# A change to a kernel

A Trainium2 kernel in Tile. Each change is traced through the code before it is run; then its result is given, and at the end why.

## The inputs

From the reference program:

~~~python
D_MODEL = 2048
BATCH = 1
SEQ = 512
DEPTH = 1
CTX_LEN = 256
GRID_W = 64
N_DIR = 2
D_MIX = D_MODEL
SSD_WIDTH = D_MIX // 2
GDN_WIDTH = D_MIX - SSD_WIDTH
SSD_HEAD_DIM = 64
SSD_HEADS = SSD_WIDTH // SSD_HEAD_DIM
SSD_GROUPS = 2
SSD_HEADS_PER_GROUP = SSD_HEADS // SSD_GROUPS
SSD_STATE = 128
SSD_CONV_DIM = SSD_WIDTH + 2 * SSD_GROUPS * SSD_STATE
GDN_HEAD_DIM = 128
GDN_HEADS = GDN_WIDTH // GDN_HEAD_DIM
GDN_CONV_DIM = 3 * GDN_WIDTH
CONV_K = 5
CHUNK = 128
EPS = 1e-6
OFF_XBC = D_MIX
OFF_DT = OFF_XBC + SSD_CONV_DIM
OFF_QKV = OFF_DT + N_DIR * SSD_HEADS
OFF_BETA = OFF_QKV + GDN_CONV_DIM
OFF_ALPHA = OFF_BETA + N_DIR * GDN_HEADS
IN_DIM = OFF_ALPHA + N_DIR * GDN_HEADS
DEPTH_2 = 2
PLE_DIM = 256
N_EVEN = (DEPTH_2 + 1) // 2
N_ODD = DEPTH_2 // 2
CHUNK_2 = 64
CONV_W = 4
A_DK = 128
A_WIDTH = D_MODEL // 2
A_HEADS = A_WIDTH // A_DK
A_DV = A_WIDTH // A_HEADS
A_QK = A_HEADS * A_DK
B_WIDTH = D_MODEL // 2
B_BLOCK = 128
B_BLOCKS = B_WIDTH // B_BLOCK
LRU_C = 8.0
def setup_inputs(seed=0):
    out = dict(first_inputs(seed))
    for name, value in second_inputs(seed + 1).items():
        if name != "x":
            out[name + "_2"] = value
    return out
def setup_inputs(seed=0):
    import zlib
    import numpy as np
    out = dict(_drawn_inputs(seed))
    spreads = {}
    factors = {'ctx': 3.457,
     'c_ctx': 4.806,
     'b_ada': 4.068,
     'post_norm_w': 3.183,
     'conv_ssd_b': 6.318,
     'ssd_d': 4.496,
     'ssd_norm_w': 3.596,
     'gdn_norm_w': 6.105,
     'e_norm_2': 4.794,
     'a_lb_logits_2': 8.0,
     'a_norm_2': 8.0,
     'b_conv_b_2': 3.45,
     'b_b_r_2': 8.0,
     'b_b_i_2': 5.551,
     'o_norm_2': 6.565,
     'c_conv_b_2': 200.0,
     'c_b_i_2': 64.0,
     'c_norm_2': 30.631,
     'ple_norm_2': 39.088,
     'final_norm_2': 20.534}
    for name, (base, spread) in spreads.items():
        noise = np.random.default_rng([zlib.crc32(name.encode()), seed]).standard_normal(out[name].shape)
        drawn = base * np.exp(spread * noise) if base else spread * noise
        out[name] = jnp.asarray(drawn.astype(out[name].dtype))
    for name, factor in factors.items():
        out[name] = (out[name] * factor).astype(out[name].dtype)
    return out
~~~

## The kernel

This version passes the check below. Parts that the changes do not touch are left out, as marked.

~~~python
import numpy as np
import concourse.bass as bass
import concourse.tile as tile
from concourse import mybir
from concourse.masks import make_identity
F32 = mybir.dt.float32
F32R = mybir.dt.float32r
AF = mybir.ActivationFunctionType
ALU = mybir.AluOpType
PSUM = bass.MemoryType.PSUM
DRAM = bass.MemoryType.DRAM
P = 128
EPS = 1e-6
FEED = dict(f0=20, q1=12, q2=8, q3=9, q4=9, ks=7, vn=7, sc=7, qk=8, so=4)
MUL, ADD, SUB, MAX, MIN = ALU.mult, ALU.add, ALU.subtract, ALU.max, ALU.min
# ... lines 16 to 61 left out
    sc = np.zeros((96, 4), f32)
# ... lines 63 to 110 left out
class Prog:
# ... lines 112 to 117 left out
    def consts(self):
# ... lines 119 to 130 left out
        for m, s in ((self.mU, 1), (self.mL, -1)):
            nc.gpsimd.memset(m, 1.0)
            nc.gpsimd.affine_select(out=m, in_=m, pattern=[[s, P]], compare_op=ALU.is_ge,
                                    fill=0.0, base=0, channel_multiplier=-s)
# ... lines 135 to 137 left out
    def gemm_steps(self, blocks, kc=16):
        nc, wp = self.nc, self.wp
# ... lines 140 to 144 left out
        for q in (self.order if kc == 16 else range(kc // qk)):
            sp = []
            for b in blocks:
                m = b["src"].shape[2]
                with self.tc.high_priority():
                    r = wp.tile([P, qk, m], F32, tag="wr", name="wr", bufs=self.wr_bufs)
                    nc.sync.dma_start(r, b["src"][:, q * qk:(q + 1) * qk, :])
                    hi = wp.tile([P, qk, m], F32R, tag="wh", name="wh", bufs=self.w_bufs)
                    lo = wp.tile([P, qk, m], F32R, tag="wl", name="wl", bufs=self.w_bufs)
                    nc.scalar.activation(out=hi, in_=r, func=AF.Copy)
                    nc.vector.tensor_tensor(out=lo, in0=r, in1=hi.bitcast(F32), op=SUB)
# ... lines 156 to 173 left out
    def gemm_tokens(self, src, done):
        nc, wp = self.nc, self.wp
        n = src.shape[2]
        ps = [self.pm.tile([P, 512], F32, tag="mm", name="mm") for _ in range(4)]
        ks = [4 * q + k for q in self.order for k in range(4)]
        for k0 in range(0, 16, 512 // n):
            kn = ks[k0:k0 + 512 // n]
            with self.tc.high_priority():
# ... lines 182 to 184 left out
                nc.scalar.activation(out=hi, in_=r, func=AF.Copy)
                nc.vector.tensor_tensor(out=lo, in0=r, in1=hi.bitcast(F32), op=SUB)
# ... lines 187 to 211 left out
        ps = self.pm.tile([P, 512], F32, tag="mm", name="mm")
        return dict(src=src, acts=[(hi, lo, ps[:m, :], id(ps))], done=done)
    def sc(self, name="sc"):
        return self.pq.tile([P, 512], F32, tag="sc", name=name)
    def split(self, raw, hi, lo, scale=None):
        nc = self.nc
        if scale is None:
            nc.scalar.activation(out=hi, in_=raw, func=AF.Copy)
            nc.vector.tensor_tensor(out=lo, in0=raw, in1=hi.bitcast(F32), op=SUB)
        else:
            nc.scalar.activation(out=hi, in_=raw, func=AF.Identity, scale=scale)
            nc.vector.scalar_tensor_tensor(out=lo, in0=raw, scalar=scale, in1=hi.bitcast(F32),
                                           op0=MUL, op1=SUB)
    def rsqrt_rows(self, acc, n, out, tmp):
        nc = self.nc
        N = acc.shape[-1]
        ps = self.sc("rs")
        nc.tensor.matmul(ps[:, :N], self.ones, acc, start=True, stop=True)
        v, tmp = tmp[0][:, :N], tmp[1][:, :N]
        nc.vector.tensor_scalar(out=v, in0=ps[:, :N], scalar1=1.0 / n, scalar2=EPS, op0=MUL, op1=ADD)
        self.tc.keep_in_program_order(nc.scalar.preload_act_table_set("natural_log_exp_and_others"))
        nc.scalar.activation(out=tmp, in_=v, func=AF.Ln)
        nc.scalar.activation(out=out, in_=tmp, func=AF.Exp, scale=-0.5)
        nc.scalar.activation(out=tmp, in_=out, func=AF.Square)
        nc.vector.scalar_tensor_tensor(out=tmp, in0=v, scalar=-0.5, in1=tmp, op0=MUL, op1=MUL)
        nc.vector.scalar_tensor_tensor(out=out, in0=tmp, scalar=1.5, in1=out, op0=ADD, op1=MUL)
    def transposes(self, ps, dst, srcs):
        nc = self.nc
        o = 0
        for s in srcs:
            a, b = s.shape
            nc.tensor.transpose(ps[:b, o:o + a], s, self.ident[:a, :a])
            o += a
    def startup(self):
        nc, D = self.nc, self.D
        self.xh, self.xl, self.ch, self.cl = [], [], [], []
        with self.tc.tile_pool(name="st", bufs=2, side="right") as st:
# ... lines 249 to 256 left out
            c4 = st.tile([P, 16, 4], F32R, name="c4", bufs=1)
            nc.scalar.activation(out=c4[:, :, 0:2], in_=cc, func=AF.Copy)
            nc.vector.tensor_tensor(out=c4[:, :, 2:4], in0=cc, in1=c4[:, :, 0:2].bitcast(F32), op=SUB)
# ... lines 260 to 262 left out
            def modulation(k):
                pr = self.sc("pr")
                for q in range(8):
# ... lines 266 to 269 left out
                    nc.scalar.activation(out=wh, in_=w, func=AF.Copy)
                    (nc.gpsimd if q % 4 == 3 else nc.vector).tensor_tensor(out=wl, in0=w, in1=wh.bitcast(F32), op=SUB)
                    for j in range(2):
                        for i, x in enumerate((wl, wh)):
                            nc.tensor.matmul(pr[0:4, 0:256], c4[:, 2 * q + j, :], x[:, j, :],
                                             start=(q + j + i == 0), stop=(q + j + i == 9))
                row = st.tile([4, 256], F32, name="row")
                nc.scalar.activation(out=row, in_=pr[0:4, 0:256], func=AF.Copy)
# ... lines 278 to 315 left out
            for s in (slice(256, 768), slice(0, 256)):
                tmp = [st.tile([P, 768], F32, name="sq")[:, 0:512] for i in range(2)]
                self.rsqrt_rows(acc[:, s], 2048, R[:, s], tmp)
# ... lines 319 to 341 left out
    def conv5(self, ps, is_lat, taps, bias, out, th):
# ... lines 343 to 351 left out
        nc.scalar.activation(out=pad[:, :, 2:n + 2], in_=pv, func=AF.Copy)
# ... lines 353 to 363 left out
        ps = self.pm.tile([P, 512], F32, tag="mm", name="mm")
        if share is None:
            pc, o = self.pm.tile([P, 512], F32, tag="mm", name="mmc"), 0
# ... lines 367 to 386 left out
    def small_done(self, ps, pc):
        nc, b1 = self.nc, self.b1
        with self.tc.tile_pool(name="sm", bufs=1, side="right") as st:
# ... lines 390 to 414 left out
            totb = tot.unsqueeze(2).to_broadcast([96, 6, P])
            v3 = lambda q: q.rearrange("p (c n) -> p c n", c=6)
            nc.vector.tensor_tensor(out=v3(x), in0=totb, in1=v3(a), op=SUB)
# ... lines 418 to 422 left out
            nc.vector.tensor_tensor(out=v3(de), in0=totb, in1=v3(a), op=SUB)
# ... lines 424 to 438 left out
            for src, s1, s2, g0 in ((a, self.AAs, self.AAg, 64), (sp, self.dts, self.beg, 32),
                                    (de, self.DEs, self.DEg, 64), (ea, self.EAs, self.EAg, 64)):
                for c0, c1 in ((0, 4), (4, 6)):
# ... lines 442 to 446 left out
                    nc.scalar.activation(out=s1[:, c0:c1], in_=qv[:, :, 0:32], func=AF.Copy)
                    nc.scalar.activation(out=s2[:, c0:c1], in_=qv[:, :, g0:g0 + 16], func=AF.Copy)
# ... lines 449 to 466 left out
    def to_tm(self, dst, lat, ctx, eng="act"):
        nc = self.nc
        for src, c0, n in ((ctx, 0, 2), (lat, 2, 4)):
# ... lines 470 to 472 left out
            nc.scalar.activation(out=dst[:, c0:c0 + n, :], in_=qv, func=AF.Copy)
    def ssd_cb(self):
# ... lines 475 to 482 left out
        for o, m in ((self.cbU, self.mU), (self.cbL, self.mL)):
            nc.vector.tensor_tensor(out=o, in0=qv, in1=m.unsqueeze(1).to_broadcast([P, 4, P]), op=MUL)
    def ssd_unit(self, u, xt):
        nc, sp = self.nc, self.sp
        h0 = 4 * u
        bc = lambda ap: ap.unsqueeze(2).to_broadcast([P, 4, 64])
# ... lines 489 to 492 left out
        for d in (1, 0):
# ... lines 494 to 496 left out
            for i, c in enumerate(order):
# ... lines 498 to 506 left out
                if i < 5:
# ... lines 508 to 513 left out
                    if H is None:
                        nc.scalar.activation(out=Hn, in_=ps[:, 0:256], func=AF.Copy)
# ... lines 516 to 520 left out
        for b in range(2):
# ... lines 522 to 524 left out
            nc.scalar.activation(out=o, in_=q, func=AF.Copy)
            nc.sync.dma_start(self.yr[2 * u + b], o)
    def ssd_diag(self, u, c, xt, y, yo, e, drow):
# ... lines 528 to 536 left out
        for r in range(4):
            f, b = h0 + r, 16 + h0 + r
            nc.vector.tensor_scalar(out=Rf[:, r], in0=Rf[:, r], scalar1=self.AAs[:, c, f:f + 1],
                                    scalar2=None, op0=SUB)
            nc.scalar.activation(out=Z[:, r], in_=self.cbL[:, c - 2], func=AF.Copy, scale=self.dts[:, c, b:b + 1])
            nc.vector.scalar_tensor_tensor(out=Rf[:, r], in0=Rb[:, r], scalar=self.AAs[:, c, b:b + 1],
                                           in1=Rf[:, r], op0=SUB, op1=MIN)
# ... lines 544 to 558 left out
    def gdn_prep(self, h):
# ... lines 560 to 569 left out
        for c in range(6):
            s = slice(c * P, (c + 1) * P)
            nc.gpsimd.tensor_scalar(out=E[:, s], in0=E[:, s], scalar1=self.AAg[:, c, h:h + 1],
                                    scalar2=None, op0=SUB)
            nc.vector.scalar_tensor_tensor(out=E[:, s], in0=Rb[:, s], scalar=self.AAg[:, c, 8 + h:9 + h],
                                           in1=E[:, s], op0=SUB, op1=MIN)
# ... lines 576 to 580 left out
        for c0, n in ((0, 4), (4, 2)):
            q = self.sc("kT")
            self.transposes(q, None, [kf[:, (c0 + i) * P:(c0 + i + 1) * P] for i in range(n)])
            nc.scalar.activation(out=kt[:, c0:c0 + n], in_=v6(q[:, :n * P]), func=AF.Copy)
# ... lines 585 to 597 left out
        for c0, n in ((0, 4), (4, 2)):
            q = self.sc("vT")
            self.transposes(q, None, [vf[:, (c0 + i) * P:(c0 + i + 1) * P] for i in range(n)])
            nc.vector.tensor_tensor(out=vt[:, c0:c0 + n], in0=v6(q[:, :n * P]),
                                    in1=ss[:, c0:c0 + n].unsqueeze(2).to_broadcast([P, n, P]), op=MUL)
# ... lines 603 to 614 left out
        for b in range(4):
            r = slice(32 * b, 32 * b + 32)
            nc.scalar.activation(out=Xc[r], in_=Xv[r, :, r], func=AF.Copy)
        xs = []
        for d in range(2):
            x = g.tile([P, 6, 32], F32, name=f"Xs{d}", bufs=1)
            nc.vector.tensor_tensor(out=x, in0=Xc, in1=self.Dg[:, h, d].unsqueeze(2).to_broadcast([P, 6, 32]),
# ... lines 622 to 627 left out
    def gdn_solve(self, h, g, eng):
# ... lines 629 to 636 left out
        for j in range(31):
            a, b = 31 - j, j + 1
            o = t[:, :a * b].rearrange("p (a b) -> p a b", b=b)
            eng.tensor_tensor(out=o, in0=T[:, j + 1:, j:j + 1].to_broadcast([n, a, b]),
                              in1=T[:, j:j + 1, 0:b].to_broadcast([n, a, b]), op=MUL)
            eng.tensor_tensor(out=T[:, j + 1:, 0:b], in0=T[:, j + 1:, 0:b], in1=o, op=SUB)
        nc.gpsimd.affine_select(out=T, in_=T, pattern=[[1, 32], [-1, 32]], compare_op=ALU.is_gt, fill=0.0,
                                base=0, channel_multiplier=0)
# ... lines 645 to 735 left out
    def gdn_load(self, h):
# ... lines 737 to 754 left out
        for b in range(4):
            nc.scalar.activation(out=W[0][R[b], :, R[b]], in_=(WB if b == 2 else WF)[R[b]], func=AF.Copy)
            nc.scalar.activation(out=W[1][R[b], :, R[b]], in_=WB[R[b]], func=AF.Copy)
        r1 = g.tile([P, 6, 32], F32, name="r1")
        r2 = g.tile([P, 6, 32], F32, name="r2")
        for b in range(4):
            nc.gpsimd.tensor_tensor(out=self.X32[R[b], :, R[b ^ 1]], in0=X[R[b], :, R[b ^ 1]],
                                    in1=D[b & 1][R[b]].unsqueeze(2).to_broadcast([32, 6, 32]), op=MUL)
        for a in range(2):
            nc.gpsimd.tensor_tensor(out=self.X64[H[a], :, H[1 - a]], in0=X[H[a], :, H[1 - a]],
                                    in1=D[a][H[a]].unsqueeze(2).to_broadcast([64, 6, 64]), op=MUL)
# ... lines 766 to 770 left out
        nc.scalar.activation(out=t1[R[0], :, 0:32], in_=ZF[R[0]], func=AF.Copy)
        nc.scalar.activation(out=t1[R[1], :, 32:64], in_=ZF[R[1]], func=AF.Copy)
        nc.scalar.activation(out=t1[R[2], :, 0:32], in_=ZB[R[2]], func=AF.Copy)
        nc.scalar.activation(out=t1[R[3], :, 32:64], in_=ZB[R[3]], func=AF.Copy)
        return dict(kf=kf, kt=kt, vt=vt, W=W, WF=WF, r1=r1, r2=r2)
    def gdn_merge(self, hd):
# ... lines 777 to 788 left out
        for b in range(4):
            nc.scalar.activation(out=self.X32[R[b], :, R[b ^ 1]], in_=q1[R[b]], func=AF.Copy)
        self.feed(FEED["q1"])
        fb = prod(32, W[0], qc)
        nc.scalar.activation(out=W[0][R[2], :, R[2]], in_=WF[R[2]], func=AF.Copy)
# ... lines 794 to 801 left out
        for a in range(2):
            nc.scalar.activation(out=self.X64[H[a], :, H[1 - a]], in_=q3[H[a]], func=AF.Copy)
        t2 = g.tile([P, 6, 64], F32, name="t2")
        nc.scalar.activation(out=t2[H[0]], in_=W[1][H[0], :, H[0]], func=AF.Copy)
        nc.scalar.activation(out=t2[H[1]], in_=W[0][H[1], :, H[1]], func=AF.Copy)
# ... lines 807 to 811 left out
    def load(self, pool, name, shape, src, bufs=1):
# ... lines 813 to 815 left out
    def gdn_step(self, h, hd, cs, S, last=False):
# ... lines 817 to 831 left out
        for d, c in enumerate(cs):
# ... lines 833 to 838 left out
            if c >= 2:
                vns[d] = g.tile([P, P], F32, name="vn", bufs=2)
                nc.scalar.activation(out=vns[d], in_=q[:, 0:P], func=AF.Copy, scale=self.Dg[:, h, d, c:c + 1])
# ... lines 842 to 845 left out
        for d, c in enumerate(cs):
# ... lines 847 to 849 left out
            if S[d] is None:
                nc.scalar.activation(out=Sn[d], in_=q[:, 0:P], func=AF.Copy)
# ... lines 852 to 861 left out
    def gdn_lat(self, h, hd, qf):
# ... lines 863 to 870 left out
        for y, m in ((g.tile([P, 512], F32, name="Yf"), self.mU), (E, self.mL)):
            nc.gpsimd.tensor_tensor(out=y.rearrange("p (c n) -> p c n", n=P), in0=E.rearrange("p (c n) -> p c n", n=P),
                                    in1=m.unsqueeze(1).to_broadcast([P, 4, P]), op=MUL)
# ... lines 874 to 892 left out
        for i in range(4):
            cs = 2 + i, 5 - i
            vn, Sn = self.gdn_step(h, hd, cs, S, last=(i == 3))
            for d, c in enumerate(cs):
# ... lines 897 to 899 left out
                if i < 2:
                    nc.scalar.activation(out=o[:, c - 2], in_=q[:, 0:P], func=AF.Copy)
# ... lines 902 to 1064 left out
    def merge(self):
# ... lines 1066 to 1069 left out
        with tc.tile_pool(name="mp", bufs=1, side="right") as g:
# ... lines 1071 to 1085 left out
            def done(m, ps):
                mg[m] = g.tile([P, 512], F32, name="mg", bufs=16)
                nc.scalar.activation(out=mg[m], in_=ps, func=AF.Copy)
# ... lines 1089 to 1093 left out
                nc.sync.dma_start(t, D["xT"][4 * q:4 * q + 4].rearrange("k p n -> p k n"))
                xr += [t[:, k] for k in range(4)]
            self.stage(D["w_out"], 16, done)
            self.rsqrt_rows(acc, 2048, acc, self.sqtmp(g))
            self.nple = 8
            a2 = self.R
            self.acts()
            for k in range(16):
                nc.vector.scalar_tensor_tensor(out=mg[k], in0=mg[k], scalar=gp[:, k:k + 1], in1=acc, op0=MUL, op1=MUL)
                nc.vector.tensor_tensor(out=mg[k], in0=mg[k], in1=xr[k], op=ADD)
                nc.sync.dma_start(self.h1D[k], mg[k])
                self.act(k, mg[k], self.v("e_norm", k))
                self.squares(g, k, mg[k], a2, nc.gpsimd)
                if k == 3:
                    for m in range(self.nple):
                        self.ple(0, m, g)
            self.norm_rows(a2, self.sqtmp(g))
    def ple_in(self, g, n):
        self.ph, self.pl = [], []
        for k in range(2 * n):
            r = self.load(g, "pr", [P, 512], self.D["pT"][k // 2, k % 2])
            hi = g.tile([P, 512], F32R, name="phi", bufs=2 * n)
            lo = g.tile([P, 512], F32R, name="plo", bufs=2 * n)
            self.split(r, hi, lo)
            self.ph.append(hi)
            self.pl.append(lo)
    def ple(self, i, m, g):
        nc = self.nc
        acc = self.pacc[i]
        def done(ps):
            t = g.tile([P, 512], F32, name="plt", bufs=2)
            nc.scalar.activation(out=t, in_=ps, func=AF.Copy)
            nc.sync.dma_start(self.plD[i][m], t)
            self.squares(g, m, t, acc, nc.gpsimd, "psq")
        self.gemm([dict(src=self.D["plew"][i, m], done=done,
                        acts=[(h, l, ps, id(ps)) for h, l, ps in
                              [(self.ph[2 * i:], self.pl[2 * i:], self.sc("pl"))]])], kc=2)
        if m == 15:
            self.rsqrt_rows(acc, 2048, self.rpl[i], self.sqtmp(g))
    def norm_rows(self, acc, tmp):
        nc = self.nc
        self.rsqrt_rows(acc, 2048, self.R, tmp)
        nc.vector.tensor_scalar(out=self.Rh, in0=self.R, scalar1=0.5, scalar2=None, op0=MUL)
    def columns(self, Rc):
        q = self.sc("Rc")
        for c in range(4):
            self.nc.tensor.matmul(q[:, c:c + 1], self.R[:, c * P:(c + 1) * P], self.ident[:, 0:1], start=True, stop=True)
        self.nc.vector.tensor_copy(Rc, q[:, 0:4])
    def scaled(self, pool, ps, rows, tag, bufs=2):
        t = pool.tile([P, 512], F32, tag=tag, name=tag, bufs=bufs)
        self.nc.vector.tensor_tensor(out=t, in0=ps, in1=rows, op=MUL)
        return t
    def silu_rows(self, pool, ps, tag, bufs=2, out=None):
        nc = self.nc
        zh = self.scaled(pool, ps, self.Rh, "zh")
        o = out if out is not None else pool.tile([P, 512], F32, tag=tag, name=tag, bufs=bufs)
        nc.scalar.activation(out=o, in_=zh, func=AF.Tanh)
        nc.vector.scalar_tensor_tensor(out=o, in0=o, scalar=1.0, in1=zh, op0=ADD, op1=MUL)
        return o
    def conv4(self, ps, taps, bias, out):
        nc = self.nc
        pad = self.pad4[self.np4 % 2]
        self.np4 += 1
        nc.vector.tensor_tensor(out=pad[:, 3:515], in0=ps, in1=self.R, op=MUL)
        nc.vector.tensor_scalar(out=out, in0=pad[:, 3:515], scalar1=taps[3], scalar2=bias, op0=MUL, op1=ADD)
        for j in range(3):
            nc.vector.scalar_tensor_tensor(out=out, in0=pad[:, j:j + 512], scalar=taps[j], in1=out, op0=MUL, op1=ADD)
    def pads4(self, pool):
        self.pad4 = [pool.tile([P, 515], F32, name=f"pad4{i}") for i in range(2)]
        self.np4 = 0
        for p in self.pad4:
            self.nc.gpsimd.memset(p[:, 0:3], 0.0)
    def even(self):
        nc, tc, D = self.nc, self.tc, self.D
        self.yF = self.dr.tile([16, P, 512], F32, name="yF2")
        with tc.tile_pool(name="ep", bufs=1, side="right") as g:
            self.g = g
            self.pads4(g)
            self.rm = g.tile([P, 512], F32, name="rm")
            nc.gpsimd.memset(self.rm, 1.0)
# ... lines 1174 to 1180 stand in the diff
                v = tmp.rearrange("p (b n) -> p b n", n=m)
                nc.gpsimd.memset(tmp, 1.0)
                nc.gpsimd.affine_select(out=v, in_=v, pattern=[[-2 * m, nb], [0, m]], compare_op=ALU.is_ge,
                                        fill=0.0, base=0, channel_multiplier=1)
                nc.gpsimd.affine_select(out=v, in_=v, pattern=[[2 * m, nb], [0, m]], compare_op=ALU.is_ge,
# ... lines 1186 to 1191 stand in the diff
            lb, kc, t0, t1 = c("lb"), c("kc"), c("lt0"), c("lt1")
            l0, l1 = self.v("lb0", 0, 8), self.v("lb1", 0, 8)
            nc.vector.tensor_tensor(out=t0, in0=l0, in1=l1, op=MAX)
            nc.vector.tensor_tensor(out=lb, in0=l0, in1=t0, op=SUB)
            nc.vector.tensor_tensor(out=t1, in0=l1, in1=t0, op=SUB)
            nc.scalar.activation(out=lb, in_=lb, func=AF.Exp)
            nc.scalar.activation(out=t1, in_=t1, func=AF.Exp)
            nc.vector.tensor_tensor(out=t0, in0=lb, in1=t1, op=ADD)
            nc.vector.reciprocal(out=t0, in_=t0)
            nc.vector.tensor_tensor(out=lb, in0=lb, in1=t0, op=MUL)
            nc.vector.tensor_tensor(out=t1, in0=t1, in1=t0, op=MUL)
            nc.vector.tensor_scalar(out=kc, in0=t1, scalar1=0.5, scalar2=None, op0=MUL)
            cn, hr, hi = c("cn"), c("hr"), c("hi")
            lam = self.v("lam", 0, 8)
            nc.vector.scalar_tensor_tensor(out=t0, in0=lam, scalar=-1.0, in1=lam, op0=MUL, op1=MAX)
            nc.scalar.activation(out=t0, in_=t0, func=AF.Exp, scale=-1.0)
            nc.scalar.activation(out=t0, in_=t0, func=AF.Ln, bias=self.ones[:, 0:1])
            nc.vector.tensor_scalar(out=cn, in0=lam, scalar1=-1.0, scalar2=0.0, op0=MUL, op1=MAX)
            nc.vector.tensor_tensor(out=cn, in0=cn, in1=t0, op=ADD)
            nc.vector.tensor_scalar(out=cn, in0=cn, scalar1=-4.0, scalar2=None, op0=MUL)
            nc.vector.tensor_scalar(out=hr, in0=self.v("bbr", 0, 8), scalar1=0.5, scalar2=None, op0=MUL)
            nc.vector.tensor_scalar(out=hi, in0=self.v("bbi", 0, 8), scalar1=0.5, scalar2=None, op0=MUL)
            bT = [None] * 8
            kT = [None] * 8
            def fa_done(h, ps):
                f = self.scaled(g, ps, self.Rh, "zh")
                b = bT[h] = g.tile([P, 512], F32, name="b", bufs=8)
                k = kT[h] = g.tile([P, 512], F32, name="k", bufs=8)
                nc.scalar.activation(out=f, in_=f, func=AF.Tanh)
                nc.vector.tensor_scalar(out=b, in0=f, scalar1=1.0, scalar2=kc[:, h:h + 1], op0=ADD, op1=MUL)
                nc.vector.tensor_scalar(out=k, in0=b, scalar1=-1.0, scalar2=t1[:, h:h + 1], op0=MUL, op1=ADD)
                if h % 4 == 3:
                    for j in range(h - 3, h + 1):
                        nc.scalar.activation(out=bT[j], in_=bT[j], func=AF.Ln, bias=lb[:, j:j + 1])
                    for j in range(h - 3, h + 1):
                        nc.vector.tensor_tensor_scan(out=bT[j], data0=self.rm, data1=bT[j], initial=0.0,
                                                     op0=MUL, op1=ADD)
            self.stage(D["e_in"][8:16], 8, fa_done)
            one = lambda j, done: self.gemm([self.lat(D["e_in"][j], self.xh, self.xl, done)])
            self.hsD = self.dr.tile([8, P, 512], F32, name="hsD")
            pend = []
            def xb_done(n):
                def f(ps):
                    xc = g.tile([P, 512], F32, tag="e", name="xc", bufs=2)
                    self.conv4(ps, [self.v(f"bc{i}", n) for i in range(4)], self.v("bcb", n), xc)
                    a = g.tile([P, 512], F32, name="a", bufs=2)
                    gx = g.tile([P, 512], F32, name="gx", bufs=2)
                    wr = self.load(g, "wr_", [P, P], D["bwr"][n])
                    wi = self.load(g, "wi_", [P, P], D["bwi"][n])
                    q = self.sc("rg")
                    nc.tensor.matmul(q, wr, xc, start=True, stop=True)
                    nc.scalar.activation(out=a, in_=q, func=AF.Tanh, scale=0.5, bias=hr[:, n:n + 1])
                    q = self.sc("rg")
                    nc.tensor.matmul(q, wi, xc, start=True, stop=True)
                    nc.scalar.activation(out=gx, in_=q, func=AF.Tanh, scale=0.5, bias=hi[:, n:n + 1])
                    nc.vector.scalar_tensor_tensor(out=gx, in0=gx, scalar=1.0, in1=xc, op0=ADD, op1=MUL)
                    nc.vector.tensor_scalar(out=a, in0=a, scalar1=1.0, scalar2=cn[:, n:n + 1], op0=ADD, op1=MUL)
                    nc.scalar.activation(out=xc, in_=a, func=AF.Tanh)
                    nc.scalar.activation(out=a, in_=a, func=AF.Exp)
                    u = g.tile([P, 512], F32, tag="qk2", name="u", bufs=2)
                    nc.scalar.activation(out=u, in_=a, func=AF.Square)
                    nc.vector.scalar_tensor_tensor(out=u, in0=u, scalar=1.0, in1=xc, op0=ADD, op1=MUL)
                    pend.append((n, a, gx, u))
                    if n % 2:
                        for _, _, _, u in pend:
                            nc.scalar.activation(out=u, in_=u, func=AF.Sqrt, scale=-1.0)
                        for j, a, gx, u in pend:
                            nc.vector.scalar_tensor_tensor(out=u, in0=gx, scalar=0.5, in1=u, op0=MUL, op1=MUL)
                            nc.vector.tensor_tensor_scan(out=u, data0=a, data1=u, initial=0.0, op0=MUL, op1=ADD)
                            nc.sync.dma_start(self.hsD[j], u)
                        pend.clear()
                return f
            Rc = g.tile([P, 4], F32, name="Rc")
            self.columns(Rc)
            def values(j):
                vt = [g.tile([P, 4, P], F32, name="vt", bufs=3) for _ in range(2)]
                def done(c, ps):
                    for i in range(2):
                        nc.scalar.activation(out=vt[i][:, c], in_=ps[:, i * P:(i + 1) * P], func=AF.Copy,
                                             scale=Rc[:, c:c + 1])
                self.gemm_tokens(D["e_v"][j], done)
                return vt
            for n in range(8):
                one(32 + n, xb_done(n))
            for h in range(8):
                box = {}
                def qd(ps):
                    box["q"] = self.silu_rows(g, ps, "qa", 2)
                def zd(ps):
                    box["z"] = self.silu_rows(g, ps, "za", 2)
                def zbd(ps):
                    y = self.silu_rows(g, ps, "zb", 2)
                    hs = self.load(g, "hs", [P, 512], self.hsD[h])
                    nc.vector.tensor_tensor(out=y, in0=y, in1=hs, op=MUL)
                    nc.sync.dma_start(self.yF[8 + h], y)
                one(h, qd)
                if h % 2 == 0:
                    vt = values(h // 2)
                else:
                    one(24 + h, zd)
                o = self.hgrn(h, box["q"], kT[h], bT[h], vt[h % 2])
                if h % 2 == 0:
                    one(24 + h, zd)
                one(40 + h, zbd)
                q = self.sc("oT")
                self.transposes(q, None, [o[:, c] for c in range(4)])
                y = g.tile([P, 512], F32, name="ya", bufs=1)
                nc.vector.scalar_tensor_tensor(out=y, in0=q, scalar=self.v("a_norm", h), in1=box["z"], op0=MUL, op1=MUL)
                nc.sync.dma_start(self.yF[h], y)
    def head_scale(self, g, o, n):
        nc = self.nc
        ss = g.tile([P, 4], F32, name="sso")
        junk = g.tile([P, n], F32, name="junk")
        for c in range(4):
            nc.scalar.activation(out=junk, in_=o[:, c], func=AF.Square, accum_out=ss[:, c:c + 1])
        nc.vector.tensor_scalar(out=ss, in0=ss, scalar1=1.0 / n, scalar2=EPS, op0=MUL, op1=ADD)
        nc.gpsimd.tensor_tensor(out=ss, in0=ss, in1=self.mhalf, op=ALU.pow)
        for c in range(4):
            nc.vector.tensor_scalar(out=o[:, c], in0=o[:, c], scalar1=ss[:, c:c + 1], scalar2=None, op0=MUL)
    def hgrn(self, h, q, k, b, vt):
        nc, g = self.nc, self.g
        c4 = lambda t: t.rearrange("p (c n) -> p c n", n=P)
        eb = g.tile([P, 512], F32, name="eb")
        nc.scalar.activation(out=eb, in_=b, func=AF.Exp)
        qd = g.tile([P, 512], F32, tag="qk2", name="qd", bufs=2)
        nc.vector.tensor_tensor(out=qd, in0=q, in1=eb, op=MUL)
        ke = g.tile([P, 512], F32, tag="qk2", name="ke", bufs=2)
        last = b[:, 127:512:128].unsqueeze(2).to_broadcast([P, 4, P])
        nc.vector.tensor_tensor(out=c4(ke), in0=last, in1=c4(b), op=SUB)
        nc.scalar.activation(out=ke, in_=ke, func=AF.Exp)
        nc.gpsimd.tensor_tensor(out=ke, in0=ke, in1=k, op=MUL)
        kt = g.tile([P, 4, P], F32, name="kt_")
        t = self.sc("kT")
        self.transposes(t, None, [ke[:, c * P:(c + 1) * P] for c in range(4)])
        nc.scalar.activation(out=kt, in_=c4(t), func=AF.Copy)
# ... lines 1327 to 1355 stand in the diff
            t = self.sc("oh")
            nc.tensor.matmul(t[:, 0:P], at[:, c], vt[:, c], start=True, stop=(S is None))
            if S is not None:
                nc.tensor.matmul(t[:, 0:P], qd[:, c * P:(c + 1) * P], S, start=False, stop=True)
            nc.scalar.activation(out=o[:, c], in_=t[:, 0:P], func=AF.Copy)
            if c < 3:
                t = self.sc("sh")
                nc.tensor.matmul(t[:, 0:P], kt[:, c], vt[:, c], start=True, stop=True)
                Sn = g.tile([P, P], F32, name="S", bufs=2)
                if S is None:
                    nc.scalar.activation(out=Sn, in_=t[:, 0:P], func=AF.Copy)
                else:
                    nc.vector.scalar_tensor_tensor(out=Sn, in0=S, scalar=eb[:, c * P + 127:c * P + 128],
                                                   in1=t[:, 0:P], op0=MUL, op1=ADD)
                S = Sn
        self.head_scale(g, o, P)
        return o
    def tail(self, i, wname, res, nxt, order):
        nc, tc, D = self.nc, self.tc, self.D
        with tc.tile_pool(name=f"tp{i}", bufs=1, side="right") as g:
            self.act_from(self.yF, order)
            H = g.tile([P, 16, 512], F32, name="hh")
            hh = [H[:, m] for m in range(16)]
            pn = g.tile([P, 16], F32, name="pn")
            nc.vector.tensor_scalar(out=pn, in0=self.v(f"ple{i}", 0, 16), scalar1=0.5, scalar2=None, op0=MUL)
            def done(m, ps):
                nc.sync.dma_start(hh[m], res[m])
                nc.vector.tensor_tensor(out=hh[m], in0=ps, in1=hh[m], op=ADD)
            if i == 0:
                self.ple_in(g, 2)
            self.stage(D[wname], 16, done, extra=range(self.nple, 32) if i == 0 else (),
                       filler=lambda m: self.ple(m // 16, m % 16, g))
            self.acts()
            for k in range(16):
                self.act(k, hh[k])
            def gdone(m, ps, c=slice(0, 512)):
                n = c.stop - c.start
                t = g.tile([P, 512], F32, name="plr", bufs=3)[:, :n]
                nc.sync.dma_start(t, self.plD[i][m][:, c])
                nc.vector.scalar_tensor_tensor(out=t, in0=t, scalar=pn[:, m:m + 1], in1=self.rpl[i][:, c], op0=MUL, op1=MUL)
                th = g.tile([P, 512], F32, name="th", bufs=2)[:, :n]
                nc.scalar.activation(out=th, in_=ps, func=AF.Tanh, scale=0.5)
                nc.vector.scalar_tensor_tensor(out=t, in0=th, scalar=1.0, in1=t, op0=ADD, op1=MUL)
                nc.vector.tensor_tensor(out=hh[m][:, c], in0=hh[m][:, c], in1=t, op=ADD)
            acc = g.tile([P, 512], F32, name="acc")
            if i == 0:
                self.stage(D["pgate"][i], 16, gdone)
                self.acts()
                for k in range(16):
                    nxt(k, hh[k])
                    self.squares(g, k, hh[k], acc)
                self.norm_rows(acc, self.sqtmp(g))
                return
            full = 16 - 5
            self.stage(D["pgate"][i], full, gdone)
            for k in range(full):
                self.squares(g, k, hh[k], acc)
            for c in slice(0, 256), slice(256, 512):
                xh, xl = [x[:, c] for x in self.xh], [x[:, c] for x in self.xl]
                for m in range(full, 16):
                    ps = self.pm.tile([P, 512], F32, tag="mm", name="mm")
                    self.gemm([dict(src=D["pgate"][i, m], acts=[(xh, xl, ps[:, 0:256], id(ps))],
                                    done=lambda ps: gdone(m, ps, c))])
                for k in range(full, 16):
                    self.squares(g, k, hh[k][:, c], acc[:, c])
                self.rsqrt_rows(acc[:, c], 2048, self.R[:, c], self.sqtmp(g))
                for k in range(16):
                    eng = nc.gpsimd if k % 4 == 3 and 0 else nc.vector
                    eng.scalar_tensor_tensor(out=hh[k][:, c], in0=hh[k][:, c], scalar=self.v("final", k),
                                             in1=self.R[:, c], op0=MUL, op1=MUL)
                    if k % 2 == 2 - 1:
                        ks = slice(k - 2 + 1, k + 1)
                        nc.sync.dma_start(self.out[ks, :, c].rearrange("k p n -> p k n"), H[:, ks, c])
    def odd(self):
        nc, tc, D = self.nc, self.tc, self.D
        self.yF = self.dr.tile([16, P, 512], F32, name="yF3")
        with tc.tile_pool(name="op", bufs=1, side="right") as g:
            self.g = g
            self.pads4(g)
            self.mhalf = g.tile([P, 4], F32, name="mhalf")
# ... lines 1436 to 1439 left out
            nc.vector.tensor_scalar(out=self.mneg, in0=self.mU, scalar1=1.0, scalar2=1e4, op0=SUB, op1=MUL)
# ... lines 1441 to 1457 left out
            def values(j):
                vt = [g.tile([P, 4, 257], F32, name="vt", bufs=4) for _ in range(2)]
                def done(c, ps):
                    for i in range(2):
                        nc.scalar.activation(out=vt[i][:, c, 0:256], in_=ps[:, i * 256:(i + 1) * 256], func=AF.Copy,
# ... lines 1463 to 1490 left out
            for h in range(8):
                box, gt = [], []
                bl = [(h, qk_done(h, box)), (8 + h, qk_done(8 + h, box))]
                if h == 0:
                    self.gemm([self.lat(D["o_small"], self.xh, self.xl, self.osmall)] +
                              [self.lat(D["o_in"][j], self.xh, self.xl, d) for j, d in bl])
                    self.columns(Rc)
                else:
                    for j, d in bl:
# ... lines 1500 to 1509 left out
    def osmall(self, ps):
# ... lines 1511 to 1520 left out
        nc.vector.scalar_tensor_tensor(out=b[f], in0=a[f], scalar=0.0, in1=b[f], op0=MIN, op1=SUB)
# ... lines 1522 to 1530 left out
        nc.vector.tensor_tensor(out=c, in0=bb, in1=m, op=SUB)
        nc.vector.tensor_tensor(out=d, in0=li, in1=bb, op=SUB)
# ... lines 1533 to 1539 left out
        nc.vector.tensor_tensor(out=v(gi), in0=v(c), in1=mst.unsqueeze(2).to_broadcast([8, 4, P]), op=ADD)
# ... lines 1541 to 1550 left out
        nc.vector.tensor_tensor(out=v(kw), in0=v(d), in1=c[:, 127:512:128].unsqueeze(2).to_broadcast([8, 4, P]), op=ADD)
# ... lines 1552 to 1562 left out
    def mlstm(self, h, q, k, vt):
        nc, g = self.nc, self.g
        dT, kwT, emT = self.tm
        c4 = lambda t: t.rearrange("p (c n) -> p c n", n=P)
# ... lines 1567 to 1569 left out
        for c in range(4):
            nc.scalar.activation(out=kw[:, c], in_=t[:, c * P:(c + 1) * P], func=AF.Copy, scale=kwT[:, c, h:h + 1])
# ... lines 1572 to 1586 left out
        for c in range(4):
# ... lines 1588 to 1592 left out
            nc.scalar.activation(out=o[:, c], in_=t[:, 0:257], func=AF.Copy)
            if c < 3:
# ... lines 1595 to 1597 left out
                if C is None:
                    nc.scalar.activation(out=Cn, in_=t[:, 0:257], func=AF.Copy)
# ... lines 1600 to 1625 left out
              tc.tile_pool(name="wp", bufs=1) as self.wp,
              tc.tile_pool(name="ap", bufs=16) as self.ap,
              tc.tile_pool(name="pm", bufs=4, space=PSUM) as self.pm):
# ... lines 1629 to 1678 left out
    I = {k: np.asarray(v) for k, v in inputs.items()}
# ... lines 1680 to 1691 left out
~~~

## The check

Each version is built for the chip and then run in the instruction-level simulator with its race detector on. The run must end, and the outputs must be finite and agree with the reference within bounds. A version can fail by a data race, a semaphore race, a deadlock, NaN or inf, wrong values, a read of memory that it has not written, or a refusal by the build. The simulator fills memory that was never written with NaN and refuses most reads of bytes that still belong to an earlier tile. Tile gives a tile its slot at its first write; tiles of one tag take their slots in the order in which the code first writes them, while other ready work may be reordered; a deadlock over slots is found when the kernel is built.

## Change 1, to the kernel above

~~~diff
--- before.py
+++ after.py
@@ -1174,7 +1174,7 @@
             nc.gpsimd.memset(self.rm[:, 0:512:128], 0.0)
             self.mhalf = g.tile([P, 4], F32, name="mhalf")
             nc.gpsimd.memset(self.mhalf, -0.5)
-            self.lm = {}
+            self.lm, self.lt = {}, {}
             tmp = g.tile([P, 64], F32, name="lmt")
             for m in (64, 32, 16, 8, 4, 2, 1):
                 nb = 64 // m
@@ -1186,6 +1186,13 @@
                                         fill=0.0, base=m - 1, channel_multiplier=-1)
                 self.lm[m] = g.tile([P, 64], mybir.dt.uint8, name=f"lm{m}")
                 nc.vector.tensor_copy(self.lm[m], tmp)
+                nc.gpsimd.memset(tmp, 1.0)
+                nc.gpsimd.affine_select(out=v, in_=v, pattern=[[-2 * m, nb], [0, m]], compare_op=ALU.is_ge,
+                                        fill=0.0, base=-m, channel_multiplier=1)
+                nc.gpsimd.affine_select(out=v, in_=v, pattern=[[2 * m, nb], [0, m]], compare_op=ALU.is_ge,
+                                        fill=0.0, base=2 * m - 1, channel_multiplier=-1)
+                self.lt[m] = g.tile([P, 64], mybir.dt.uint8, name=f"lt{m}")
+                nc.vector.tensor_copy(self.lt[m], tmp)
             self.im = g.tile([P, P], mybir.dt.uint8, name="im")
             nc.vector.tensor_copy(self.im, self.ident)
             c = lambda n: g.tile([P, 8], F32, name=n)
@@ -1327,29 +1334,33 @@
         at = g.tile([P, 4, P], F32, name="at")
         nc.gpsimd.memset(at, 0.0)
         for m in (64, 32, 16, 8, 4, 2, 1):
-            nb = 256 // m
-            bl = lambda x: x.rearrange("p (b s n) -> p b s n", s=2, n=m)
+            bl = lambda x: x.rearrange("p (i b s n) -> p i b s n", i=2, s=2, n=m)
             e = g.tile([P, 512], F32, tag="e", name="e", bufs=2)
-            ref = bl(b)[:, :, 0, m - 1:m].to_broadcast([P, nb, m])
-            nc.gpsimd.tensor_tensor(out=bl(e)[:, :, 0], in0=ref, in1=bl(b)[:, :, 0], op=SUB)
-            nc.vector.tensor_tensor(out=bl(e)[:, :, 1], in0=bl(b)[:, :, 1], in1=ref, op=SUB)
+            e0, e1 = bl(e)[:, :, :, 0], bl(e)[:, :, :, 1]
+            ref = bl(b)[:, :, :, 0, m - 1:m].to_broadcast([P, 2, 128 // m, m])
+            nc.gpsimd.tensor_tensor(out=e0, in0=ref, in1=bl(b)[:, :, :, 0], op=SUB)
+            nc.vector.tensor_tensor(out=e1, in0=bl(b)[:, ::-1, :, 1], in1=ref[:, ::-1], op=SUB)
             nc.scalar.activation(out=e, in_=e, func=AF.Exp)
-            nc.gpsimd.tensor_tensor(out=bl(e)[:, :, 0], in0=bl(e)[:, :, 0], in1=bl(k)[:, :, 0], op=MUL)
-            nc.vector.tensor_tensor(out=bl(e)[:, :, 1], in0=bl(e)[:, :, 1], in1=bl(q)[:, :, 1], op=MUL)
+            nc.gpsimd.tensor_tensor(out=e0, in0=e0, in1=bl(k)[:, :, :, 0], op=MUL)
+            nc.vector.tensor_tensor(out=e1, in0=e1, in1=bl(q)[:, ::-1, :, 1], op=MUL)
             t = self.sc("lv")
-            for c in range(4):
-                ec = e[:, c * P:(c + 1) * P]
-                nc.tensor.matmul(t[:, c * 64:(c + 1) * 64].rearrange("p (b n) -> p b n", n=m), ec, bl(ec)[:, :, 1],
+            for p in range(2):
+                nc.tensor.matmul(t[:, p * P:(p + 1) * P], e[:, p * P:(p + 1) * P], e[:, 256 + p * P:256 + (p + 1) * P],
                                  start=True, stop=True)
-            for c in range(4):
-                nc.vector.copy_predicated(out=bl(at[:, c])[:, :, 1],
-                                          mask=self.lm[m].rearrange("p (b n) -> p b n", n=m),
-                                          data=t[:, c * 64:(c + 1) * 64].rearrange("p (b n) -> p b n", n=m))
+            for i, mask in (0, self.lm[m]), (1, self.lt[m]):
+                bl = lambda x: x.rearrange("p c (b s n) -> p c b s n", s=2, n=m)[:, :, :, 1 - i]
+                nc.vector.copy_predicated(
+                    out=bl(at[:, 2 * i:2 * i + 2]),
+                    mask=mask.rearrange("p (b n) -> p b n", n=m).unsqueeze(1).to_broadcast([P, 2, 64 // m, m]),
+                    data=bl(c4(t)[:, 0:2]))
         t = self.sc("dg")
         for c in range(4):
             s = slice(c * P, (c + 1) * P)
             nc.tensor.matmul(t[:, s], k[:, s], q[:, s], start=True, stop=True)
         nc.vector.copy_predicated(out=at, mask=self.im.unsqueeze(1).to_broadcast([P, 4, P]), data=c4(t))
+        t = self.sc("aT")
+        self.transposes(t, None, [at[:, 2], at[:, 3]])
+        nc.scalar.activation(out=at[:, 2:4], in_=t[:, 0:256].rearrange("p (c n) -> p c n", n=P), func=AF.Copy)
         o = g.tile([P, 4, P], F32, name="o")
         S = None
         for c in range(4):
~~~

### Trace

**Step 1. The hunks.**
- Hunk 1 adds the dict `self.lt`.
- Hunk 2 rewrites `tmp` for each m and copies it into a new uint8 tile `lt{m}` [128, 64] in pool `ep`.
- Hunk 3a redefines `bl` as `p i b s n`. It touches `e` (tag `e`), `b`, `k` and `q`, and the vector operands get `::-1` on i.
- Hunk 3b turns four matmuls of 64 columns into two of 128 columns in PSUM tile `lv`, columns 0:256.
- Hunk 3c turns four `copy_predicated` into two per level, into `at[:, 0:2]` and `at[:, 2:4]`, with a broadcast mask.
- Hunk 3d adds PSUM tile `aT`, two transposes, and a copy back into `at[:, 2:4]`.

**Step 2. What `at` must hold.** `matmul(t[:, 0:P], at[:, c], vt[:, c])` contracts over partitions, so `at[key, c, query]` is required. In the passing code the s=0 half of a 2m block holds `k·exp(ref−b)` and the s=1 half holds `q·exp(b−ref)`. The mask `lm` keeps partition p in block b when `p − 2mb ≥ 0` and `m−1 + 2mb − p ≥ 0`, so the rows are [2mb, 2mb+m−1].

**Step 3. The mask `lt`.** Does it pick the second halves? The first select gives `p − 2mb − m ≥ 0` and the second gives `2m−1 − p + 2mb ≥ 0`.
- m=64, b=0: rows 64..127.
- m=8, b=3: rows 56..63.
- m=1, b=63: row 127.

These are the s=1 rows of each block. `nc.gpsimd.memset(tmp, 1.0)` overwrites `tmp` after `tensor_copy(self.lm[m], tmp)` reads it. Tile tracks that write-after-read on the tile, and it likewise orders the chain of Pool writes. The growth is 7 × 64 bytes per partition, too small to sum. Every byte of `lt{m}` is written by `tensor_copy(self.lt[m], tmp)` in `even`, before `hgrn` reads it.

**Step 4. Contents of `e`.** Here i selects columns 0:256 (chunks 0, 1) or 256:512 (chunks 2, 3), with 128/m blocks each, and 2·(128/m)·2·m = 512.
- `e0[i]` is `ref[i] − b[i, s=0]`, later multiplied by `k[i, s=0]`.
- `e1[i]` is `b[1−i, s=1] − ref[1−i]`, later multiplied by `q[1−i, s=1]`. The operands `b`, `ref` and `q` are all reversed together.

So `e[:, 0:128]` holds keys of chunk 0 in its s=0 columns and queries of chunk 2 in its s=1 columns. `e[:, 256:384]` holds keys of chunk 2 and queries of chunk 0. All 512 columns are written before `Exp`. Each exponent is one that the passing code also forms, only stored 256 columns away. It is a sum of `Ln` values of gates at most 1, so `Exp` stays finite.

**Step 5. The matmuls.** For p=0, `t[r, col] = Σ e[:, r]·e[:, 256+col]`.
- r in s=0 and col in s=1 gives key(chunk 0)·query(chunk 0), laid out [key, query].
- r in s=1 and col in s=0 gives query(chunk 2)·key(chunk 2), laid out [query, key].
- The other two pairings mix chunks and must be masked out.

For p=1 the operands are `e[:, 128:256]` and `e[:, 384:512]`, which give chunks 1 and 3 in `t[:, 128:256]`. Both matmuls use `start=True, stop=True` in one bank. The Trainium skill, "PSUM — Partial Sum Buffer", states that a first-in-group matmul clears the written bits but not the data. Nothing accumulates here, so columns 0:128 survive the second matmul.

**Step 6. The predicated copies.**
- i=0: index `1 − i` = 1 and mask `lm`. Rows are s=0 and columns are s=1 of the same block, taken from `c4(t)[:, 0:2]` into `at[:, 0:2]`. That is the first pairing. At m=64 it covers rows 0..63 and columns 64..127.
- i=1: index 0 and mask `lt`. Rows are s=1 and columns are s=0, written into `at[:, 2:4]`. Panel p maps to chunk 2+p, matching step 5. At m=1, b=5 it covers row 11 and column 10, which is query 11 against key 10.

Both entries of a kept pair share one block's `ref`, so the product carries `exp(b_q − b_k)`. Only columns 0:256 of `lv` are read, and both matmuls wrote them on all 128 partitions. The inner `bl` closes over `i` but is called within the same trip, and the outer `bl` is rebound at the top of the next m. The data is the single PSUM input, and `out` and `mask` are in SBUF starting at partition 0.

**Step 7. Diagonal and transpose.** The `dg` copy writes only the diagonal through `self.im`, which a transpose leaves in place. Chunks 2 and 3 are now lower-triangular [query, key], with zeros from `memset(at, 0.0)` elsewhere. `self.transposes(t, None, [at[:, 2], at[:, 3]])` writes `aT[:, 0:128]` and `aT[:, 128:256]` in fp32. The scalar copy reads exactly `t[:, 0:256]` and returns [key, query] to `at[:, 2:4]`. It depends on the transposes through `aT`, so their reads of `at` are complete. The `oh` matmuls for c=2 and c=3 then wait on that write.

**Step 8. Slots of tag `sc`.** The order of first writes is `kT`, seven `lv`, `dg`, `aT`, `oh`. The bufs of `pq` are left out. With even one slot, `aT` needs `dg` released, and that happens at the `im` copy which the transposes need anyway. `oh` for c=0 needs `aT` released, which happens at the scalar copy, and that copy waits on nothing later. No cycle forms. Tag `e` keeps one tile per level with `bufs=2`, each released after its matmuls.

**Step 9. Operand legality.** The shapes are counted by free dims.
- `e0`, `e1` and `ref` are [128, 2, 128/m, m], which is three free dims.
- `out`, `mask` and `data` of the copies are [128, 2, 64/m, m], also three free dims. The mask has step 0 on the chunk dim, like the `im` broadcast.

The Trainium skill, "SBUF — State Buffer", states that an operand is a start address with step and count pairs in a 4-D layout, and that later dims step within the partition. The reversed dim starts at column 256 plus an offset, with step −256 and count 2, so it stays inside the 512-column row. The same page records a VectorE read with a backward step as measured on trn2, and −256 fits the 16-bit step field. The reversed views go only to `nc.vector`, and GpSimd touches no PSUM. The slicing code that handles `::-1`, including on the broadcast `ref`, is not printed. Both vector inputs start at partition 0, so the quadrant hang condition is not met.

**Step 10. Forecast.** No fault follows from the printed lines. The riskiest new access is the i=1 copy from `lv` into `at[:, 2:4]`. It is closed by `base=-m` and `base=2 * m - 1`, which select query rows, and by the `aT` transpose, which restores [key, query]. The remaining risk is a build refusal of the `::-1` views or of the 4-D predicated operands. That refusal is possible but no printed rule requires it. The version is expected to pass.

Verdict before the run: it passes the check (chance of passing: 85 in 100).

### Result

The version deadlocked.

~~~text
DeadlockException: Deadlock detected!
Tile at_16979 (needed by I-16980, InstMemset from kernel.py::1335) is waiting for a slot of tag 'at' (without tag= or offset=, a tile's tag is its name) of pool 'ep' (bufs=1); all of that tag's slots are held by at_16511.
Tile wr__15527 (needed by I-15528, InstDMACopy from kernel.py::814) is waiting for a slot of tag 'wr_' (without tag= or offset=, a tile's tag is its name) of pool 'ep' (bufs=1); all of that tag's slots are held by wr__15429.
Tile wi__15529 (needed by I-15530, InstDMACopy from kernel.py::814) is waiting for a slot of tag 'wi_' (without tag= or offset=, a tile's tag is its name) of pool 'ep' (bufs=1); all of that tag's slots are held by wi__15431.
Tile zh_14990 (needed by I-14991, InstTensorTensor from kernel.py::1144) is waiting for a slot of tag 'zh' (without tag= or offset=, a tile's tag is its name) of pool 'ep' (bufs=2); all of that tag's slots are held by zh_14976, zh_14983.
Tile lt1_14662 (needed by I-14665, InstTensorTensor from kernel.py::1203) is waiting for a slot of tag 'lt1' (without tag= or offset=, a tile's tag is its name) of pool 'ep' (bufs=1); all of that tag's slots are held by lt1_14655.
Tile mm_15172 (needed by I-15179, InstMatmult from kernel.py::169) is waiting for a slot of tag 'mm' (without tag= or offset=, a tile's tag is its name) of pool 'pm' (bufs=4); all of that tag's slots are held by mm_14686, mm_14687, mm_15012, mm_15092.
Tile wh_15291 (needed by I-15293, InstActivation from kernel.py::154) is waiting for a slot of tag 'wh' (without tag= or offset=, a tile's tag is its name) of pool 'wp' (bufs=6); all of that tag's slots are held by wh_15175, wh_15193, wh_15211, wh_15229, wh_15255, wh_15273.
Tile wr_15385 (needed by I-15386, InstDMACopy from kernel.py::151) is waiting for a slot of tag 'wr' (without tag= or offset=, a tile's tag is its name) of pool 'wp' (bufs=4); all of that tag's slots are held by wr_15289, wr_15307, wr_15349, wr_15367.
[cut]
~~~

## Trying a fix

The message says tile lt1_14662, wanted by the subtraction at line 1203, waits for a slot of tag 'lt1' in pool 'ep' with bufs=1, and that slot is held by lt1_14655. A tile without `tag=` or `offset=` takes its name as the tag. Hunk 2 names its masks `name=f"lt{m}"`, so at m=1, the last trip, the uint8 mask is named lt1. The older line `lb, kc, t0, t1 = c("lb"), c("kc"), c("lt0"), c("lt1")` asks for a float tile of the same name. The mask, written first, is read by every `hgrn`, whose work needs `t1` through `fa_done`, so the mask cannot be released before `t1` is written, and `t1` cannot be written before the mask is released. The waits on zh, mm, wh and wr, and likely those on at and wr_, follow from it; the message is cut. A repair can give the masks a tag of their own. None of the printed names in pool 'ep' begins with "ltm", and renaming the mask leaves the older lines alone.

~~~diff
--- before.py
+++ after.py
@@ -1192,5 +1192,5 @@
                 nc.gpsimd.affine_select(out=v, in_=v, pattern=[[2 * m, nb], [0, m]], compare_op=ALU.is_ge,
                                         fill=0.0, base=2 * m - 1, channel_multiplier=-1)
-                self.lt[m] = g.tile([P, 64], mybir.dt.uint8, name=f"lt{m}")
+                self.lt[m] = g.tile([P, 64], mybir.dt.uint8, name=f"ltm{m}")
                 nc.vector.tensor_copy(self.lt[m], tmp)
             self.im = g.tile([P, P], mybir.dt.uint8, name="im")
~~~

With the masks named ltm64 to ltm1, tag 'lt1' belongs to the float tile alone, and the float `lt0` and `lt1` each have their slot. The price is one small tile more in pool 'ep', 64 bytes per partition before padding. What the deadlock hid is still open: whether the build takes the `::-1` views and the predicated operands with three free dims. The index arithmetic of the two panels holds when recounted, so a pass is likely. Chance of passing: 86 in 100.

The patched version passed the check.

The passing run confirms that the shared tag was the fault and that the `::-1` views and the predicated operands are accepted; the patched version was not run on a chip. The patch cures the fault for the check, adds no order and keeps the whole change. It costs one more small slot in pool `ep`. Beside the failing version that is 32 bytes per partition before padding, and not the 64 given above the run, because the shared slot was already 64 bytes for the mask and the float tile's own slot is 32. Renaming the float tile `c("lt1")` would mend it as well. No run tested the hunks one by one.

## Why change 1 failed

The deciding rule is in the message: without `tag=` or `offset=`, a tile's tag is its name, and pool `ep` has bufs=1, so two tiles of one name that pass no `bufs=` of their own share a single slot, and the second waits until the first is released. The mask keeps that slot until its last reader, the m=1 `copy_predicated` in `hgrn` for h=7. Before the change `c("lt1")` was the only printed user of the tag, so nothing competed with it.

On a chip. The build stops while the instructions are being ordered, so no program exists and nothing reaches a chip.

The trace in hindsight. Step 3 went wrong. It checked the new tiles for size ("7 × 64 bytes per partition, too small to sum") and for who writes them, and never compared the names `lt{m}` with those already in pool `ep`. Its figure is off for the same reason: in the failing version the mask of m=1 shares the slot of `t1`, so there are six new slots of 64 bytes and one that grows from 32 to 64. The patched version has seven new ones. Expanding the f-string over (64, 32, 16, 8, 4, 2, 1) and reading on to the line that holds `c("lt1")`, with `c = lambda n: g.tile([P, 8], F32, name=n)`, would have shown the clash.

Step 8's "No cycle forms" covered only tags `sc` and `e`, and step 10's "No fault follows from the printed lines" is false. So is its sentence that the remaining risk was a build refusal of the `::-1` views or the predicated operands. The patched version keeps both and passes, so they were no fault for the check. The index work of steps 5 to 7 recounts correctly; in step 4, "only stored 256 columns away" holds for the s=1 half alone, since the s=0 half stays in place.

To carry over. When a change adds tiles, compare each new name or tag with those already in that pool, and expand every value of a name that comes from an f-string. A collision deadlocks when all slots of the tag are held and none can be released before the waiting tile is written; with bufs=1 it is enough that a reader of the first tile depends on the second.
